# A change to a kernel

A Trainium2 kernel in Tile. Each change is traced through the code before it is run; then its result is given, and at the end why.

## The inputs

From the reference program:

~~~python
D_MODEL = 1024
BATCH = 1
SEQ = 256
DEPTH = 1
ATTN_HEADS = 6
ATTN_HEAD_DIM = 64
ATTN_WIDTH = ATTN_HEADS * ATTN_HEAD_DIM
MOBA_BLOCK = 256
MOBA_TOPK = 3
MOBA_QUERY_CHUNK = 64
SSD_HEADS = 6
SSD_HEAD_DIM = 64
SSD_WIDTH = SSD_HEADS * SSD_HEAD_DIM
SSD_GROUPS = 2
SSD_STATE = 128
SSD_CONV = 4
SSD_CHUNK = 128
XBC_WIDTH = SSD_WIDTH + 2 * SSD_GROUPS * SSD_STATE
POOL_WINDOWS = (2, 4, 8, 16)
POOL_GROUPS = len(POOL_WINDOWS)
POOL_GROUP_DIM = 64
POOL_WIDTH = POOL_GROUPS * POOL_GROUP_DIM
MIX_WIDTH = ATTN_WIDTH + SSD_WIDTH + POOL_WIDTH
IN_PROJ_WIDTH = 3 * ATTN_WIDTH + SSD_WIDTH + XBC_WIDTH + SSD_HEADS + POOL_WIDTH
FFN_HIDDEN = ((8 * D_MODEL // 3 + 255) // 256) * 256
NORM_EPS = 1e-6
NEG_INF = -1e30
CTX_LEN = 256
GRID_W = 64
N_HEADS = 8
HEAD_DIM = 64
D_ATTN = N_HEADS * 2 * HEAD_DIM
D_HYENA = D_MODEL
SHORT_CONV = 3
FILTER_EMB = 33
FILTER_ORDER = 64
DECAY_TARGET = 1e-2
FAST_DECAY_PCT = 0.3
SLOW_DECAY_PCT = 1.5
D_FF = 2816
ROPE_THETA = 10000.0
def setup_inputs(seed=0):
    out = dict(first_inputs(seed))
    for name, value in second_inputs(seed + 1).items():
        if name != "x":
            out[name + "_2"] = value
    return out
def setup_inputs(seed=0):
    import zlib
    import numpy as np
    out = dict(_drawn_inputs(seed))
    spreads = {}
    factors = {'conv_b': 3.688,
     'b_ada_2': 3.528,
     'norm_g_2': 4.758,
     'hy_conv_b_2': 8.0,
     'filt_b1_2': 6.502,
     'filt_b2_2': 5.885,
     'filt_b3_2': 4.794,
     'filt_freq_2': 8.0,
     'lambda_k1_2': 8.0,
     'subln_g_2': 8.0}
    for name, (base, spread) in spreads.items():
        noise = np.random.default_rng([zlib.crc32(name.encode()), seed]).standard_normal(out[name].shape)
        drawn = base * np.exp(spread * noise) if base else spread * noise
        out[name] = jnp.asarray(drawn.astype(out[name].dtype))
    for name, factor in factors.items():
        out[name] = (out[name] * factor).astype(out[name].dtype)
    return out
~~~

## The kernel

This version passes the check below. Parts that the changes do not touch are left out, as marked.

~~~python
import math
from contextlib import ExitStack
import numpy as np
import concourse.bass as bass
import concourse.tile as tile
import concourse.bacc as bacc
from concourse import mybir
from concourse.bass_utils import run_bass_kernel_spmd
F32 = mybir.dt.float32
F32R = mybir.dt.float32r
I32 = mybir.dt.int32
AF = mybir.ActivationFunctionType
OP = mybir.AluOpType
AX = mybir.AxisListType
T = 256
DM = 1024
HID1 = 2816
HID2 = 2816
EPS = 1e-6
# ... lines 20 to 38 left out
    def add(self, name, n):
        self.at[name] = (self.n, n)
        self.n += n
# ... lines 42 to 50 left out
def rows(v):
    v = np.asarray(v).reshape(1, -1)
    return np.broadcast_to(v, (128, v.shape[1]))
def pad128(v):
    out = np.zeros((128, 1), np.float32)
    out[:v.shape[0], 0] = v
    return out
# ... lines 58 to 66 left out
    for p0, n in groups:
# ... lines 68 to 70 left out
GRP1 = groups_of(HID1 // 256, 4)
GRP2 = groups_of(HID2 // 256, 4)
def const_tables():
# ... lines 74 to 140 left out
    dec = np.exp(arg.astype(np.float64)).astype(f32)
    t["decay"] = dec.reshape(2, 128, DM).transpose(1, 0, 2)
    return {k: np.ascontiguousarray(v.astype(np.float32)) for k, v in t.items()}
def prep(i):
    a = {}
    g = {k: np.asarray(v) for k, v in i.items()}
    a["x"] = np.ascontiguousarray(kblocks(g["x"][0].T))
    a["ctx"] = np.ascontiguousarray(kblocks(g["ctx_2"][0].T))
    p = {
        "norm_mix": cols(g["norm_mix"]), "norm_ffn": cols(g["norm_ffn"]),
        "norm_final": cols(g["norm_final"]), "norm_g": cols(g["norm_g_2"]), "b_ada": cols(g["b_ada_2"]),
# ... lines 152 to 159 stand in the diff
    a["params"] = np.ascontiguousarray(np.concatenate([p[k] for k in PARAMS.at], axis=1))
    a["cc"] = np.ascontiguousarray(np.stack([g["c_2"].reshape(-1), g["c_ctx_2"].reshape(-1)]))
    w_in = g["w_in"][0]
    colsel = np.concatenate([np.arange(WIN_START[n] + 128 * j, WIN_START[n] + 128 * j + 128) for n, j in WIN_BLOCKS])
    a["w_in"] = chunked(w_in[:, colsel])
    a["w_v0"] = np.ascontiguousarray(kblocks(w_in[:, 768:1024]))
    a["w_v1"] = np.ascontiguousarray(kblocks(np.concatenate([w_in[:, 1024:1152], w_in[:, 2432:2438]], axis=1)))
# ... lines 167 to 172 left out
    a["w_gu"] = chunked(g["w_gate_up"][0])
    a["w_dn"] = down_groups(g["w_down"][0], GRP1)
    a["w_ada"] = np.ascontiguousarray(g["w_ada_2"][0].T.reshape(72, 128, DM))
    for s in range(2):
        a[f"w_fi{s}"] = chunked(g["w_ff_in_2"][0, s])
        a[f"w_fo{s}"] = down_groups(g["w_ff_out_2"][0, s], GRP2)
    a["w_in2"] = chunked(g["w_in_2"][0])
    a["w_hy"] = chunked(g["w_hy_out_2"][0])
    a["w_da"] = chunked(g["w_da_out_2"][0])
# ... lines 182 to 189 stand in the diff
    nc = tc.nc
    V, S, P, PE = nc.vector, nc.scalar, nc.gpsimd, nc.tensor
    dbg = dbg or {}
    cst = ctx.enter_context(tc.tile_pool(name="cst", bufs=1))
    wp = ctx.enter_context(tc.tile_pool(name="wp", bufs=1))
    big = ctx.enter_context(tc.tile_pool(name="big", bufs=1))
    tmp = ctx.enter_context(tc.tile_pool(name="tmp", bufs=1))
    psp = ctx.enter_context(tc.tile_pool(name="psp", bufs=1, space=bass.MemoryType.PSUM))
    NB8 = 13
    def view(t, shape):
# ... lines 200 to 205 left out
        elif len(shape) == 4:
            v = v.rearrange("p (a b c) -> p a b c", a=shape[1], b=shape[2])
        elif len(shape) == 5:
            v = v.rearrange("p (a b c d) -> p a b c d", a=shape[1], b=shape[2], c=shape[3])
        return v
    def new(pool, cap, shape, dt, name, tag, bufs):
        return view(pool.tile([128, cap], dt, name=name, tag=tag, bufs=bufs), shape)
    def s8(name, shape, dt=F32):
        return new(big, 2048, shape, dt, name, "s8", NB8)
    def t2(name, shape, dt=F32):
# ... lines 216 to 221 stand in the diff
        return new(psp, 512, shape, F32, name, "mm", 4)
    def sm_ps(name, shape):
        return new(psp, 512, shape, F32, name, "sm", 4)
    def show(name, ap):
        if name in dbg:
            nc.sync.dma_start(dbg[name], ap)
    def f(ap):
        return ap.bitcast(F32)
    prm = cst.tile([128, PARAMS.n], F32, name="prm")
    nc.sync.dma_start(prm, A["params"])
    def pc(name, j=0, n=1):
        o, _ = PARAMS.at[name]
        return prm[:, o + j:o + j + n]
# ... lines 235 to 237 left out
    ident = cst.tile([128, 128], F32, name="ident")
# ... lines 239 to 247 left out
    ones = cst.tile([128, 128], F32, name="ones")
    V.memset(ones, 1.0)
    def split(src, hi, lo):
        S.copy(hi, src)
        V.tensor_tensor(lo, src, f(hi), op=OP.subtract)
    def chunk(src, kb, w):
        raw = new(wp, 2048, [128, kb, w], F32, "raw", "raw", 3)
        nc.sync.dma_start(raw, src)
        h0 = (kb + 1) // 2
        his, los = [], []
        for a, b in ((0, h0), (h0, kb)):
            hi = new(wp, 1024, [128, b - a, w], F32R, "whi", "whi", 4)
            lo = new(wp, 1024, [128, b - a, w], F32R, "wlo", "wlo", 4)
            split(raw[:, a:b], hi, lo)
            his.append(hi)
            los.append(lo)
        def get(k, c0, c1):
            i, kk = (0, k) if k < h0 else (1, k - h0)
            return his[i][:, kk, c0:c1], los[i][:, kk, c0:c1]
        return get
    def flat(name, off, kb, w=CHUNK):
        src = A[name]
# ... lines 270 to 273 left out
        PE.matmul(ps, wh, xh, start=first, stop=False)
        PE.matmul(ps, wh, xl, start=False, stop=False)
        PE.matmul(ps, wl, xh, start=False, stop=last)
# ... lines 277 to 279 left out
    def tm_block(ps, get, w, hh, hl, tb, ks):
        t0 = tb * 128
        for n, k in enumerate(ks):
            wh, wl = get(k, 0, w)
            xh, xl = hh(k)[:, t0:t0 + 128], hl(k)[:, t0:t0 + 128]
            PE.matmul(ps, xh, wh, start=n == 0, stop=False)
            PE.matmul(ps, xh, wl, start=False, stop=False)
            PE.matmul(ps, xl, wh, start=False, stop=n == len(ks) - 1)
    def kb_of(t):
        return lambda k: t[:, k, :]
    def rsqrt(y, m, n):
        mh = tiny("mh", [128, n])
        q = tiny("nq", [128, n])
        V.tensor_scalar(y.bitcast(I32), m.bitcast(I32), -0.5, 1597463007.0, op0=OP.mult, op1=OP.add)
        V.tensor_scalar(mh, m, -0.5, None, op0=OP.mult)
        for _ in range(3):
            V.tensor_tensor(q, y, y, op=OP.mult)
            V.tensor_tensor(q, q, mh, op=OP.mult)
            V.scalar_tensor_tensor(y, q, 1.5, y, op0=OP.add, op1=OP.mult)
    class Stat:
        def __init__(self, nm):
# ... lines 301 to 319 stand in the diff
            rsqrt(r, m, 2)
            return r
    def bcast_tok(r):
        ps = sm_ps("rb", [128, T])
        for j in range(2):
            b = t1("rbc", [128, 128])
            V.tensor_copy(b, r[:, j:j + 1].to_broadcast([128, 128]))
            PE.matmul(ps[:, j * 128:j * 128 + 128], b, ident, start=True, stop=True)
        return ps
    def norm_apply(src, rb, gcol, shift, hh, hl):
        for b in range(8):
            t = t1("nt", [128, T])
            V.scalar_tensor_tensor(t, src[:, b], gcol(b), rb, op0=OP.mult, op1=OP.mult)
            if shift is None:
                S.copy(hh[:, b], t)
                V.tensor_tensor(hl[:, b], t, f(hh[:, b]), op=OP.subtract)
            else:
                S.activation(hh[:, b], t, AF.Identity, bias=shift(b))
                V.scalar_tensor_tensor(hl[:, b], t, shift(b), f(hh[:, b]), op0=OP.add, op1=OP.subtract)
    def pair_new(nm):
        return s8(nm + "h", [128, 8, T], F32R), s8(nm + "l", [128, 8, T], F32R)
# ... lines 341 to 343 left out
    rb = bcast_tok(st.rstd())
    hh, hl = pair_new("hx")
    norm_apply(x, rb, lambda b: pc("norm_mix", b), None, hh, hl)
    K8 = list(range(8))
    HH, HL = kb_of(hh), kb_of(hl)
# ... lines 349 to 353 left out
    modc = cst.tile([128, 40], F32, name="modc")
    def wada(name, shape):
        return new(tmp, DM, shape, F32, name, "wada", 3)
    def ada(j0, j1):
        for c in range(j0, j1):
            w = wada("wada", [128, DM])
            nc.gpsimd.dma_start(w, A["w_ada"][c])
            if c < 40:
                jk = wada("jk", [128, DM])
                V.scalar_tensor_tensor(jk, w, 1.0, cc[:, 1], op0=OP.mult, op1=OP.mult, accum_out=modc[:, c:c + 1])
            V.scalar_tensor_tensor(w, w, 1.0, cc[:, 0], op0=OP.mult, op1=OP.mult, accum_out=mod[:, c:c + 1])
    xc = s8("xc", [128, 7, T])
    qk1 = s8("qk1", [128, 6, T])
# ... lines 367 to 374 stand in the diff
            src = ps[:, j]
            if nm == "xbc":
                t = t1("cv", [128, T])
                S.activation(t, src, AF.Identity, bias=pc("conv_b", i), scale=pc("conv_w", 3 * 7 + i))
                for k in range(3):
                    d = 3 - k
                    V.scalar_tensor_tensor(t[:, d:], src[:, :T - d], pc("conv_w", k * 7 + i), t[:, d:],
                                           op0=OP.mult, op1=OP.add)
                S.activation(xc[:, i], t, AF.Silu)
            elif nm == "q":
                S.mul(qk1[:, i], src, 0.125)
            elif nm == "k":
                S.copy(qk1[:, 3 + i], src)
            elif nm == "p":
                S.copy(pl[:, i, 16:], src)
            else:
                S.activation(z1[:, i], src, AF.Silu)
    def win_chunk(c):
        get = chunk(A["w_in"][c], 8, 256)
        ps = mm_ps("win", [128, 2, T])
# ... lines 395 to 420 stand in the diff
    S.activation(ab, ab, AF.Exp)
    den = tiny("den", [128, 2, 6])
    V.tensor_scalar(den, ab, 2.0, None, op0=OP.add)
    V.reciprocal(den, den)
    V.tensor_tensor(ab, ab, den, op=OP.mult)
    s2_ = tiny("s2", [128, 2, 6])
    V.tensor_tensor(s2_, ab, ab, op=OP.mult)
    pol = tiny("pol", [128, 2, 6])
    V.tensor_scalar(pol, s2_, 2.0 / 17, 2.0 / 15, op0=OP.mult, op1=OP.add)
    for kk in (13, 11, 9, 7, 5, 3, 1):
        V.tensor_tensor(pol, pol, s2_, op=OP.mult)
        V.tensor_scalar(pol, pol, 2.0 / kk, None, op0=OP.add)
    V.tensor_tensor(pol, pol, ab, op=OP.mult)
    dt = tiny("dt", [128, 2, 6])
    V.scalar_tensor_tensor(dt, dtr, 0.0, pol, op0=OP.max, op1=OP.add)
    al = tiny("al", [128, 6])
    S.activation(al, pc("a_log", 0, 6), AF.Exp)
    dta = tiny("dta", [128, 2, 6])
    V.scalar_tensor_tensor(dta, dt, -1.0, bc6(al), op0=OP.mult, op1=OP.mult)
    ps = sm_ps("acu", [128, 2, 6])
    for c in range(2):
        PE.matmul(ps[:, c], tri, dta[:, c], start=True, stop=True)
    acum = tiny("acum", [128, 2, 6])
    V.tensor_copy(acum, ps)
    ps = sm_ps("tot", [128, 6])
    PE.matmul(ps, ones, dta[:, 0], start=True, stop=True)
# ... lines 447 to 454 stand in the diff
            PE.transpose(ps[:, 2 * b:2 * b + 2].rearrange("p a c -> p (a c)"), xc[:, b, c * 128:c * 128 + 128], ident)
        V.tensor_tensor(xdt[c], ps, dt[:, c, :, None].to_broadcast([128, 6, 64]), op=OP.mult)
    V.tensor_tensor(xdd, xdt[0], dend[:, :, None].to_broadcast([128, 6, 64]), op=OP.mult)
    ps = sm_ps("bT", [128, 2, 128])
    for g in range(2):
        PE.transpose(ps[:, g], xc[:, 3 + g, 0:128], ident)
    bT = t1("bT", [128, 2, 128])
    S.copy(bT, ps)
    ps = sm_ps("stt", [128, 6, 64])
# ... lines 464 to 479 stand in the diff
            h = 2 * b + hh_
            g = h // 3
            o = 64 * hh_
            psa = sm_ps("psa", [128, 2, 128])
            for c in range(2):
# ... lines 485 to 532 stand in the diff
            h = 2 * b + hh_
            o = 64 * hh_
            sc = sm_ps("sc", [128, 3, 128])
            PE.matmul(sc[:, 0], qk1[o:o + 64, b, 0:128], qk1[o:o + 64, 3 + b, 0:128], start=True, stop=True)
            PE.matmul(sc[:, 1:3].rearrange("p a c -> p (a c)"), qk1[o:o + 64, b, 128:256], qk1[o:o + 64, 3 + b, :],
                      start=True, stop=True)
            sm = t2("sm", [128, 3, 128])
# ... lines 540 to 542 left out
            nm = tiny("nm", [128, 2])
            V.tensor_reduce(nm[:, 0:1], sm[:, 0], axis=AX.X, op=OP.max, negate=True)
            V.tensor_reduce(nm[:, 1:2], sm[:, 1:3].rearrange("p a c -> p (a c)"), axis=AX.X, op=OP.max, negate=True)
            ssum = tiny("ssum", [128, 2])
            S.activation(sm[:, 0], sm[:, 0], AF.Exp, bias=nm[:, 0:1], accum_out=ssum[:, 0:1])
            S.activation(sm[:, 1:3].rearrange("p a c -> p (a c)"), sm[:, 1:3].rearrange("p a c -> p (a c)"), AF.Exp,
                         bias=nm[:, 1:2], accum_out=ssum[:, 1:2])
            V.reciprocal(ssum, ssum)
            V.tensor_scalar(sm[:, 0], sm[:, 0], ssum[:, 0:1], None, op0=OP.mult)
            V.tensor_scalar(sm[:, 1:3], sm[:, 1:3], ssum[:, 1:2], None, op0=OP.mult)
            pt = sm_ps("pt", [128, 3, 128])
            for i in range(3):
                PE.transpose(pt[:, i], sm[:, i], ident)
            PT = t2("PT", [128, 3, 128])
            S.copy(PT, pt)
            PE.matmul(po[o:o + 64, :], v1[:, 0, h * 64:h * 64 + 64], PT[:, 0:2].rearrange("p a c -> p (a c)"),
# ... lines 559 to 572 stand in the diff
    V.tensor_tensor(A0[:, :, D], pl[:, :, D], pl[:, :, sh(1)], op=OP.add)
    V.tensor_tensor(A1[64:128, 0, D], A0[64:128, 0, D], A0[64:128, 0, sh(2)], op=OP.add)
    V.tensor_tensor(A1[:, 1, D], A0[:, 1, D], A0[:, 1, sh(2)], op=OP.add)
    V.tensor_copy(A1[0:64, 0, D], A0[0:64, 0, D])
    V.tensor_tensor(A0[:, 1, D], A1[:, 1, D], A1[:, 1, sh(4)], op=OP.add)
    V.tensor_tensor(A1[64:128, 1, D], A0[64:128, 1, D], A0[64:128, 1, sh(8)], op=OP.add)
    V.tensor_copy(A1[0:64, 1, D], A0[0:64, 1, D])
    V.tensor_tensor(A1[:, :, D], A1[:, :, D], pinv, op=OP.mult)
    V.tensor_tensor(A1[:, :, D], A1[:, :, D], pl[:, :, D], op=OP.subtract)
    for b in range(2):
        ps = sm_ps("pp", [128, T])
        PE.matmul(ps, pw[:, b], A1[:, b, D], start=True, stop=True)
# ... lines 585 to 589 left out
    CH, CL = kb_of(ch), kb_of(cl)
    for c in range(4):
        get = chunk(A["w_out"][c], 8, 256)
        ps = mm_ps("wo", [128, 2, T])
# ... lines 594 to 597 left out
    show("x1", x)
    rb = bcast_tok(st.rstd())
    hh, hl = pair_new("hf")
    norm_apply(x, rb, lambda b: pc("norm_ffn", b), None, hh, hl)
# ... lines 602 to 614 stand in the diff
        C2 = float(np.float32(int((2 * math.pi - C1) * 2 ** 20) / 2 ** 20))
# ... lines 616 to 698 stand in the diff
                fm_block(pg[:, ob], ga, ob * 128, SH, SL, K8)
            pu = mm_ps("pu", [128, 2, T])
            for ob in range(2):
# ... lines 702 to 717 stand in the diff
                return (lambda k: s_["hid"][k // 4][:, (k // 2) % 2, 0, k % 2],
                        lambda k: s_["hid"][k // 4][:, (k // 2) % 2, 1, k % 2])
            def dn(ss, c):
                get = chunk(flat(wdn, off + c * kb * 128 * 256, kb), kb, 256)
                for s_ in ss:
                    h_, l_ = gh(s_)
                    ps = mm_ps("pd", [128, 2, T])
                    for ob in range(2):
                        fm_block(ps[:, ob], get, ob * 128, h_, l_, list(range(kb)))
                    s_["sink"](ps, c, gi == 0, last)
            if last and tail:
                for s_ in streams:
                    for c in range(4):
                        dn([s_], c)
                    s_["done"]()
            else:
                for c in range(4):
                    dn(streams, c)
                if last:
                    for s_ in streams:
                        s_["done"]()
            off += kb * 128 * DM
            if hook:
                hook(gi)
    st1 = Stat("x")
    def sink1(ps, c, first, last):
# ... lines 744 to 747 left out
    def ada_next(n):
        j0, j1 = acc_[0], acc_[0] + n
        if n == 0:
            return
        ada(j0, j1)
        acc_[0] = j1
# ... lines 754 to 762 stand in the diff
        return lambda b: t[:, b:b + 1]
    def sh_col(m_, k):
        return lambda b: m_[:, 8 * k + b:8 * k + b + 1]
    def g_col(nm, m_, k, g_, half):
        t = cst.tile([128, 8], F32, name=nm)
        V.scalar_tensor_tensor(t, m_[:, 8 * k:8 * k + 8], 0.5 if half else 1.0, pc("norm_g", 8 * g_, 8),
                               op0=OP.mult, op1=OP.mult)
# ... lines 770 to 781 stand in the diff
        V.scalar_tensor_tensor(x[:, b], x[:, b], pc("norm_final", b), rb, op0=OP.mult, op1=OP.mult)
        if b % 2:
            stx.add(x[:, b - 1:b + 1])
    show("xs", x)
    rb = bcast_tok(stx.rstd())
    hh, hl = pair_new("h0")
    norm_apply(x, rb, a_col("Ax0", mod, 1, 0), sh_col(mod, 0), hh, hl)
    def post_norm(nm, acc, stat, cg, res, nstat):
        rb_ = bcast_tok(stat.rstd())
        for b in range(8):
            t = t1("pn", [128, T])
            V.scalar_tensor_tensor(t, acc[:, b], cg(b), rb_, op0=OP.mult, op1=OP.mult)
# ... lines 794 to 796 left out
    def ff_stream(nm, hh_, hl_, m_, gate, gpost, res, nstat):
        acc = s8("fo" + nm, [128, 8, T])
        stat = Stat(nm)
        def sink(ps, c, first, last):
            d = acc[:, 2 * c:2 * c + 2]
            if first:
                S.copy(d, ps)
            else:
                V.tensor_tensor(d, d, ps, op=OP.add)
            if last:
                stat.add(d)
        def done():
            cg = g_col("cg" + nm + str(gate), m_, gate, gpost, True)
            post_norm(nm, acc, stat, cg, res, nstat)
# ... lines 811 to 817 stand in the diff
    hh, hl = pair_new("hm")
    norm_apply(x, rb, a_col("Ax2", mod, 4, 2), sh_col(mod, 3), hh, hl)
    rb = bcast_tok(st2c.rstd())
    hch, hcl = pair_new("hmc")
    norm_apply(cx, rb, a_col("Ac2", modc, 4, 2), sh_col(modc, 3), hch, hcl)
    HH, HL, CHH, CHL = kb_of(hh), kb_of(hl), kb_of(hch), kb_of(hcl)
    lam = tiny("lam", [128, 2])
    lj = t1("lj", [128, 64])
    for i in range(2):
        V.scalar_tensor_tensor(lj, pc("lam", 128 * i, 64), 1.0, pc("lam", 128 * i + 64, 64), op0=OP.mult, op1=OP.mult,
                               accum_out=lam[:, i:i + 1])
    S.activation(lam, lam, AF.Exp)
    nlam = cst.tile([128, 1], F32, name="nlam")
    V.scalar_tensor_tensor(nlam, lam[:, 0:1], -1.0, lam[:, 1:2], op0=OP.mult, op1=OP.add)
    V.tensor_scalar(nlam, nlam, LAM_INIT, None, op0=OP.subtract)
    sg = cst.tile([128, 128], F32, name="sg8")
    V.tensor_scalar(sg, pc("subln", 0, 128), 1.0 - LAM_INIT, None, op0=OP.mult)
    def rotate(dst, src):
# ... lines 836 to 838 left out
        V.tensor_tensor(dst, src, rope[:, None, 0, :].to_broadcast([128, 2, T]), op=OP.mult)
        V.tensor_tensor(dst, dst, sw, op=OP.add)
    qf = s8("qf", [128, 8, T])
    kx = s8("kx", [128, 8, T])
    kc = s8("kc", [128, 8, T])
    vx = s8("vx", [128, 2, DM])
    vc = s8("vc", [128, 2, DM])
    for c in range(4):
        get = chunk(A["w_in2"][12 + c], 8, 256)
        ps = mm_ps("pq", [128, 2, T])
        for ob in range(2):
            fm_block(ps[:, ob], get, ob * 128, HH, HL, K8)
# ... lines 851 to 857 stand in the diff
            fm_block(ps[:, ob], get, ob * 128, HH, HL, K8)
        t = t2("qs", [128, 2, T])
        S.copy(t, ps)
        rotate(kx[:, 2 * c:2 * c + 2], t)
        ps = mm_ps("pkc", [128, 2, T])
# ... lines 863 to 881 stand in the diff
                qs = slice(qb * 128, qb * 128 + 128)
                pts = []
                nm = tiny("nm", [128, 2])
                sm2 = tiny("sm2", [128, 2])
                for mp in range(2):
                    r_ = slice(64 * mp, 64 * mp + 64)
                    sc = sm_ps("dsc", [128, 512])
                    PE.matmul(sc[:, 0:256], qf[r_, h, qs], kx[r_, h, :], start=True, stop=True)
                    PE.matmul(sc[:, 256:512], qf[r_, h, qs], kc[r_, h, :], start=True, stop=True)
                    V.tensor_reduce(nm[:, mp:mp + 1], sc, axis=AX.X, op=OP.max, negate=True)
                    e = t2("e", [128, 512])
                    S.activation(e, sc, AF.Exp, bias=nm[:, mp:mp + 1], accum_out=sm2[:, mp:mp + 1])
# ... lines 894 to 910 left out
                S.activation(jk, po, AF.Square, accum_out=ss[:, c:c + 1])
        V.tensor_scalar(ss, ss, 1.0 / 128, EPS, op0=OP.mult, op1=OP.add)
        rr = tiny("rr", [128, 8])
        rsqrt(rr, ss, 8)
        for h2 in range(2):
            ps = sm_ps("oT", [128, 2, T])
            for hi_ in range(2):
                hl_ = 2 * h2 + hi_
                h = 4 * hg + hl_
                for qb in range(2):
                    c = hl_ * 2 + qb
                    V.scalar_tensor_tensor(o[:, qb, h], o[:, qb, h], rr[:, c:c + 1], sg, op0=OP.mult, op1=OP.mult)
# ... lines 923 to 930 stand in the diff
        S.activation(dst, src, AF.Identity, bias=pc("hy_b", blk), scale=pc("hy_w", 24 + blk))
        V.scalar_tensor_tensor(dst[:, 1:], src[:, :T - 1], pc("hy_w", blk), dst[:, 1:], op0=OP.mult, op1=OP.add)
        V.scalar_tensor_tensor(dst[:, :T - 1], src[:, 1:], pc("hy_w", 48 + blk), dst[:, :T - 1],
                               op0=OP.mult, op1=OP.add)
    def hy_chunk(c):
        get = chunk(A["w_in2"][c], 8, 256)
        ps = mm_ps("pz", [128, 2, T])
        for ob in range(2):
            fm_block(ps[:, ob], get, ob * 128, HH, HL, K8)
        return ps
    for c in range(4):
        ps = hy_chunk(4 + c)
        for ob in range(2):
            conv3(u[:, 2 * c + ob], ps[:, ob], 8 + 2 * c + ob)
        ps = hy_chunk(8 + c)
# ... lines 946 to 950 left out
        ps = hy_chunk(c)
# ... lines 952 to 956 left out
    tf = tb8[:, 0:1024].rearrange("p (a b) -> p a b", a=2)
# ... lines 958 to 961 left out
    for tb in range(2):
# ... lines 963 to 968 left out
    for qc in range(4):
        cs = slice(qc * 256, qc * 256 + 256)
# ... lines 971 to 983 left out
        V.tensor_tensor(ta, pim, KB, op=OP.mult)
        V.tensor_tensor(sp[:, 0:2], sp[:, 0:2], ta, op=OP.subtract)
        V.tensor_tensor(sp[:, 2:4], pre, KB, op=OP.mult)
        tb_ = t2("tb", [128, 2, 256])
# ... lines 988 to 990 left out
        for c in range(2):
            blk = 2 * qc + c
            ps = sm_ps("yfm", [128, T])
            for i in range(4):
                PE.matmul(ps, sp[:, i, c * 128:c * 128 + 128], ti[:, i], start=i == 0, stop=i == 3)
            t = t1("yt", [128, T])
            S.activation(t, ps, AF.Copy, scale=fs[:, blk:blk + 1])
            V.scalar_tensor_tensor(t, u[:, blk], pc("hy_bias", blk), t, op0=OP.mult, op1=OP.add)
# ... lines 999 to 1005 stand in the diff
    for i, base in ((0, 28), (1, 24)):
        for c in range(4):
            get = chunk(A["w_in2"][base + c], 8, 256)
            ps = mm_ps("pgt", [128, 2, T])
            for ob in range(2):
                fm_block(ps[:, ob], get, ob * 128, HH, HL, K8)
            S.activation(th[i][:, 2 * c:2 * c + 2], ps, AF.Tanh, scale=0.5)
    for c in range(4):
        get = chunk(A["w_da"][c], 8, 256)
        ps = mm_ps("pda", [128, 2, T])
# ... lines 1016 to 1018 left out
        V.scalar_tensor_tensor(d, d, 1.0, ps, op0=OP.add, op1=OP.mult)
# ... lines 1020 to 1022 left out
        ps = mm_ps("phy", [128, 2, T])
# ... lines 1024 to 1026 left out
        V.scalar_tensor_tensor(d, d, 1.0, ps, op0=OP.add, op1=OP.mult)
# ... lines 1028 to 1035 left out
        ps = mm_ps("pwo", [128, 2, T])
# ... lines 1037 to 1043 left out
    rb = bcast_tok(st3.rstd())
    hh, hl = pair_new("h1")
# ... lines 1046 to 1049 left out
def kernel(**inputs):
    arrays = prep(inputs)
    nc = bacc.Bacc("TRN2", target_bir_lowering=False, num_devices=1)
    A = {}
    feed = {}
    for k, v in arrays.items():
        nm = "in_" + k + "_dram"
        A[k] = nc.dram_tensor(nm, v.shape, F32, kind="ExternalInput").ap()
# ... lines 1058 to 1064 left out
~~~

## The check

Each version is built for the chip and then run in the instruction-level simulator with its race detector on. The run must end, and the outputs must be finite and agree with the reference within bounds. A version can fail by a data race, a semaphore race, a deadlock, NaN or inf, wrong values, a read of memory that it has not written, or a refusal by the build. The simulator fills memory that was never written with NaN and refuses most reads of bytes that still belong to an earlier tile. Tile gives a tile its slot at its first write; tiles of one tag take their slots in the order in which the code first writes them, while other ready work may be reordered; a deadlock over slots is found when the kernel is built.

## Change 1, to the kernel above

~~~diff
--- before.py
+++ after.py
@@ -152,8 +152,8 @@
         "conv_w": cols(g["conv_w"]), "conv_b": cols(g["conv_b"]), "ssd_norm": cols(g["ssd_norm"]),
         "pool_scale": cols(g["pool_scale"]), "d_skip": cols(np.repeat(g["d_skip"].reshape(-1), 64)),
         "hy_w": cols(g["hy_conv_w_2"]), "hy_b": cols(g["hy_conv_b_2"]), "hy_bias": cols(g["hy_bias_2"]),
-        "fb1": pad128(g["filt_b1_2"][0]), "fb2": pad128(g["filt_b2_2"][0]), "fb3": pad128(g["filt_b3_2"][0]),
-        "ffreq": pad128(g["filt_freq_2"][0]), "dt_bias": rows(g["dt_bias"]), "a_log": rows(g["a_log"]),
+        "fb1": pad128(g["filt_b1_2"][0]), "fb2": pad128(g["filt_b2_2"][0]), "fb3": pad128(np.tile(g["filt_b3_2"][0], 2)),
+        "ffreq": pad128(np.tile(g["filt_freq_2"][0], 2)), "dt_bias": rows(g["dt_bias"]), "a_log": rows(g["a_log"]),
         "lam": rows(np.concatenate([g["lambda_q1_2"], g["lambda_k1_2"], g["lambda_q2_2"], g["lambda_k2_2"]], axis=1)),
         "subln": rows(g["subln_g_2"]),
     }
@@ -182,8 +182,8 @@
     a["w_o"] = chunked(g["w_o_2"][0])
     a["fw1"] = np.ascontiguousarray(g["filt_w1_2"][0])
     a["fw2"] = np.ascontiguousarray(g["filt_w2_2"][0])
-    a["fw3"] = np.ascontiguousarray(g["filt_w3_2"][0])
-    a["fw4"] = np.ascontiguousarray(g["filt_w4_2"][0])
+    a["fw3"] = np.ascontiguousarray(np.concatenate([g["filt_w3_2"][0]] * 2, axis=1))
+    a["fw4"] = np.ascontiguousarray(np.concatenate([g["filt_w4_2"][0][:, :DM], g["filt_w4_2"][0][:, DM:]], axis=0))
     a.update(const_tables())
     return a
 def body(ctx, tc, A, out, dbg=None):
@@ -216,6 +216,8 @@
         return new(tmp, 512, shape, dt, name, "t2", 8)
     def t1(name, shape, dt=F32):
         return new(tmp, 256, shape, dt, name, "t1", 6)
+    def stat_acc(name):
+        return new(tmp, 256, [128, T], F32, name, "stat", 2)
     def tiny(name, shape):
         return new(tmp, 16, shape, F32, name, "tiny", 16)
     def mm_ps(name, shape):
@@ -301,19 +303,18 @@
             self.acc = None
             self.nm = nm
         def add(self, src):
+            sq = t2("sq" + self.nm, [128, 2, T])
+            S.activation(sq, src, AF.Square)
             if self.acc is None:
-                self.acc = t2("ac" + self.nm, [128, 2, T])
-                S.activation(self.acc, src, AF.Square)
+                self.acc = stat_acc("ac" + self.nm)
+                V.tensor_tensor(self.acc, sq[:, 0], sq[:, 1], op=OP.add)
             else:
-                sq = t2("sq" + self.nm, [128, 2, T])
-                S.activation(sq, src, AF.Square)
-                V.tensor_tensor(self.acc, self.acc, sq, op=OP.add)
+                V.tensor_tensor(self.acc, self.acc, sq[:, 0], op=OP.add)
+                V.tensor_tensor(self.acc, self.acc, sq[:, 1], op=OP.add)
         def rstd(self, n=DM):
             ps = sm_ps("st", [128, 2])
             for j in range(2):
-                for i in range(2):
-                    PE.matmul(ps[:, j:j + 1], self.acc[:, i, j * 128:j * 128 + 128], ones[:, 0:1],
-                              start=i == 0, stop=i == 1)
+                PE.matmul(ps[:, j:j + 1], self.acc[:, j * 128:j * 128 + 128], ones[:, 0:1], start=True, stop=True)
             m = tiny("m", [128, 2])
             V.tensor_scalar(m, ps, 1.0 / n, EPS, op0=OP.mult, op1=OP.add)
             r = tiny("r", [128, 2])
@@ -367,8 +368,9 @@
     vz1 = s8("vz1", [128, 6 * T])
     v1 = vz1[:, 0:768].rearrange("p (b c) -> p b c", b=2)
     z1 = vz1[:, 768:1536].rearrange("p (b c) -> p b c", b=3)
-    pl = s8("pl", [128, 2, 16 + T])
-    V.memset(pl[:, :, 0:16], 0.0)
+    plm = s8("plm", [128, 3, 2, 16 + T])
+    pl = plm[:, 0]
+    V.memset(plm[:, :, :, 0:16], 0.0)
     dtr = tiny("dtr", [128, 2, 6])
     def evac_win(ps, items):
         for j, (nm, i) in enumerate(items):
@@ -395,26 +397,20 @@
         for ob in range(2):
             fm_block(ps[:, ob], get, ob * 128, HH, HL, K8)
         evac_win(ps, WIN_BLOCKS[2 * c:2 * c + 2])
-    for c in range(2):
-        win_chunk(c)
-    getv = chunk(A["w_v1"], 8, 134)
-    ps = mm_ps("pv1", [128, 2, 134])
-    for tb in range(2):
-        tm_block(ps[:, tb], getv, 134, HH, HL, tb, K8)
-    S.copy(v1[:, :, 256:384], ps[:, :, 0:128])
-    V.tensor_copy(dtr, ps[:, :, 128:134])
-    getv = chunk(A["w_v0"], 8, 256)
-    win_chunk(2)
-    ps = mm_ps("pv0", [128, 2, 256])
-    for tb in range(2):
-        tm_block(ps[:, tb], getv, 256, HH, HL, tb, K8)
-    S.copy(v1[:, :, 0:256], ps)
-    for c in range(3, 9):
-        win_chunk(c)
-    ch, cl = pair_new("cat")
+    def v_chunk(nm, w):
+        getv = chunk(A[nm], 8, w)
+        ps = mm_ps("p" + nm, [128, 2, w])
+        for tb in range(2):
+            tm_block(ps[:, tb], getv, w, HH, HL, tb, K8)
+        return ps
     def bc6(ap):
         return ap[:, None, :].to_broadcast([128, 2, 6])
-    V.tensor_tensor(dtr, dtr, bc6(pc("dt_bias", 0, 6)), op=OP.add)
+    for c in range(3):
+        win_chunk(c)
+    ps = v_chunk("w_v1", 134)
+    S.copy(v1[:, :, 256:384], ps[:, :, 0:128])
+    V.tensor_tensor(dtr, ps[:, :, 128:134], bc6(pc("dt_bias", 0, 6)), op=OP.add)
+    win_chunk(3)
     ab = tiny("ab", [128, 2, 6])
     V.tensor_scalar(ab, dtr, -1.0, None, op0=OP.mult)
     V.tensor_tensor(ab, ab, dtr, op=OP.min)
@@ -447,8 +443,11 @@
     dend = tiny("dend", [128, 6])
     V.tensor_tensor(dend, ps, acum[:, 0], op=OP.subtract)
     S.activation(dend, dend, AF.Exp)
-    xdt = t2("xdt0", [128, 6, 64]), t2("xdt1", [128, 6, 64])
-    xdd = t2("xdd", [128, 6, 64])
+    ssb = s8("ssb", [128, 2048])
+    xdt = [ssb[:, 384 * i:384 * i + 384].rearrange("p (a b) -> p a b", a=6) for i in range(2)]
+    xdd = ssb[:, 768:1152].rearrange("p (a b) -> p a b", a=6)
+    prev = ssb[:, 1152:1536].rearrange("p (a b) -> p a b", a=6)
+    GT = ssb[:, 1536:2048].rearrange("p (a b) -> p a b", a=4)
     for c in range(2):
         ps = sm_ps("xT", [128, 6, 64])
         for b in range(3):
@@ -464,16 +463,13 @@
     for g in range(2):
         PE.matmul(ps[:, 3 * g:3 * g + 3].rearrange("p a c -> p (a c)"), bT[:, g],
                   xdd[:, 3 * g:3 * g + 3].rearrange("p a c -> p (a c)"), start=True, stop=True)
-    prev = t2("prev", [128, 6, 64])
     S.copy(prev, ps)
     ps = sm_ps("G", [128, 4, 128])
     for g in range(2):
         for c in range(2):
             PE.matmul(ps[:, 2 * g + c], xc[:, 3 + g, c * 128:c * 128 + 128], xc[:, 5 + g, c * 128:c * 128 + 128],
                       start=True, stop=True)
-    GT = t2("GT", [128, 4, 128])
     S.copy(GT, ps)
-    ys = s8("ys", [128, 3, T])
     for b in range(3):
         psy = sm_ps("psy", [128, T])
         for hh_ in range(2):
@@ -485,48 +481,23 @@
                 db = t1("db", [128, 128])
                 V.tensor_copy(db, dta[:, c, h:h + 1].to_broadcast([128, 128]))
                 PE.matmul(psa[:, c], db, tri, start=True, stop=True)
-            ea = t1("ea", [128, 128])
-            S.activation(ea, psa[:, 1], AF.Exp)
-            cea = t1("cea", [128, 128])
-            V.tensor_tensor(cea, ea, xc[:, 5 + g, 128:256], op=OP.mult)
-            M = t1("M", [128, 2, 128])
+            M = t2("M", [128, 3, 128])
+            S.activation(M[:, 2], psa[:, 1], AF.Exp)
+            V.tensor_tensor(M[:, 2], M[:, 2], xc[:, 5 + g, 128:256], op=OP.mult)
             for c in range(2):
                 V.scalar_tensor_tensor(M[:, c], psa[:, c], acum[:, c, h:h + 1], smask, op0=OP.subtract, op1=OP.add)
-            S.activation(M, M, AF.Exp)
-            V.tensor_tensor(M, M, GT[:, 2 * g:2 * g + 2], op=OP.mult)
+            S.activation(M[:, 0:2], M[:, 0:2], AF.Exp)
+            V.tensor_tensor(M[:, 0:2], M[:, 0:2], GT[:, 2 * g:2 * g + 2], op=OP.mult)
             PE.matmul(psy[o:o + 64, 0:128], xdt[0][:, h], M[:, 0], start=True, stop=True)
             PE.matmul(psy[o:o + 64, 128:256], xdt[1][:, h], M[:, 1], start=True, stop=False)
-            PE.matmul(psy[o:o + 64, 128:256], prev[:, h], cea, start=False, stop=True)
-        V.scalar_tensor_tensor(ys[:, b], xc[:, b], pc("d_skip", b), psy, op0=OP.mult, op1=OP.add)
-    V.tensor_tensor(ys, ys, z1, op=OP.mult)
-    gsel = cst.tile([128, 3, 2], F32, name="gsel")
-    V.memset(gsel, 0.0)
-    V.memset(gsel[:, 0, 0:1], 1.0)
-    V.memset(gsel[0:64, 1, 0:1], 1.0)
-    V.memset(gsel[64:128, 1, 1:2], 1.0)
-    V.memset(gsel[:, 2, 1:2], 1.0)
-    sq = wada("ysq", [128, 3, T])
-    S.activation(sq, ys, AF.Square)
-    ps = sm_ps("gst", [128, 2, 2])
-    for tb in range(2):
-        for b in range(3):
-            PE.matmul(ps[:, tb], sq[:, b, tb * 128:tb * 128 + 128], gsel[:, b], start=b == 0, stop=b == 2)
-    m = tiny("m", [128, 2, 2])
-    V.tensor_scalar(m, ps, 1.0 / 192, EPS, op0=OP.mult, op1=OP.add)
-    r = tiny("r", [128, 2, 2])
-    rsqrt(r.rearrange("p a b -> p (a b)"), m.rearrange("p a b -> p (a b)"), 4)
-    rbs = []
-    for tb in range(2):
-        RB = t2("RB", [128, 2, 192])
-        V.tensor_copy(RB, r[:, tb, :, None].to_broadcast([128, 2, 192]))
-        rbs.append(RB.rearrange("p a b -> p (a b)"))
-    for b in range(3):
-        ps = sm_ps("rbg", [128, T])
-        for tb in range(2):
-            PE.matmul(ps[:, tb * 128:tb * 128 + 128], rbs[tb][:, b * 128:b * 128 + 128], ident, start=True, stop=True)
-        t = t1("nt", [128, T])
-        V.scalar_tensor_tensor(t, ys[:, b], pc("ssd_norm", b), ps, op0=OP.mult, op1=OP.mult)
-        split(t, ch[:, 3 + b], cl[:, 3 + b])
+            PE.matmul(psy[o:o + 64, 128:256], prev[:, h], M[:, 2], start=False, stop=True)
+        V.scalar_tensor_tensor(xc[:, b], xc[:, b], pc("d_skip", b), psy, op0=OP.mult, op1=OP.add)
+    win_chunk(4)
+    win_chunk(5)
+    win_chunk(6)
+    ps = v_chunk("w_v0", 256)
+    S.copy(v1[:, :, 0:256], ps)
+    ch, cl = pair_new("cat")
     for b in range(3):
         po = sm_ps("po", [128, T])
         for hh_ in range(2):
@@ -559,14 +530,44 @@
                       start=True, stop=False)
             PE.matmul(po[o:o + 64, 128:256], v1[:, 1, h * 64:h * 64 + 64], PT[:, 2], start=False, stop=True)
         split(po, ch[:, b], cl[:, b])
-    pinv = new(tmp, 512, [128, 2, T], F32, "pinv", "pinv", 1)
+    win_chunk(7)
+    win_chunk(8)
+    gsel = cst.tile([128, 3, 2], F32, name="gsel")
+    V.memset(gsel, 0.0)
+    V.memset(gsel[:, 0, 0:1], 1.0)
+    V.memset(gsel[0:64, 1, 0:1], 1.0)
+    V.memset(gsel[64:128, 1, 1:2], 1.0)
+    V.memset(gsel[:, 2, 1:2], 1.0)
+    ys = z1
+    sq = wada("ysq", [128, 3, T])
+    for b in range(3):
+        V.tensor_tensor(ys[:, b], xc[:, b], z1[:, b], op=OP.mult)
+        S.activation(sq[:, b], ys[:, b], AF.Square)
+    ps = sm_ps("gst", [128, 2, 2])
+    for tb in range(2):
+        for b in range(3):
+            PE.matmul(ps[:, tb], sq[:, b, tb * 128:tb * 128 + 128], gsel[:, b], start=b == 0, stop=b == 2)
+    m = tiny("m", [128, 2, 2])
+    V.tensor_scalar(m, ps, 1.0 / 192, EPS, op0=OP.mult, op1=OP.add)
+    r = tiny("r", [128, 2, 2])
+    rsqrt(r.rearrange("p a b -> p (a b)"), m.rearrange("p a b -> p (a b)"), 4)
+    rbs = []
+    for tb in range(2):
+        RB = t2("RB", [128, 2, 192])
+        V.tensor_copy(RB, r[:, tb, :, None].to_broadcast([128, 2, 192]))
+        rbs.append(RB.rearrange("p a b -> p (a b)"))
+    for b in range(3):
+        ps = sm_ps("rbg", [128, T])
+        for tb in range(2):
+            PE.matmul(ps[:, tb * 128:tb * 128 + 128], rbs[tb][:, b * 128:b * 128 + 128], ident, start=True, stop=True)
+        t = t1("nt", [128, T])
+        V.scalar_tensor_tensor(t, ys[:, b], pc("ssd_norm", b), ps, op0=OP.mult, op1=OP.mult)
+        split(t, ch[:, 3 + b], cl[:, 3 + b])
+    pinv = t2("pinv", [128, 2, T])
     nc.gpsimd.dma_start(pinv, A["pinv"])
     pw = cst.tile([128, 2, 128], F32, name="pw")
     nc.gpsimd.dma_start(pw, A["pool_w"])
-    pm = s8("pm", [128, 2, 2, 16 + T])
-    A0, A1 = pm[:, 0], pm[:, 1]
-    V.memset(A0[:, :, 0:16], 0.0)
-    V.memset(A1[:, :, 0:16], 0.0)
+    A0, A1 = plm[:, 1], plm[:, 2]
     D = slice(16, 16 + T)
     def sh(n):
         return slice(16 - n, 16 + T - n)
@@ -602,13 +603,13 @@
     kscr = nc.dram_tensor("kscr", [128, 5, DM], F32, kind="Internal").ap()
     fs = cst.tile([128, 8], F32, name="fsum")
     def hyena_filter():
-        zf = new(tmp, 512, [33, T], F32, "zf", "pinv", 1)
+        zf = t1("zf", [33, T])
         nc.gpsimd.dma_start(zf, A["zfeat"])
-        fw = tmp.tile([64, 3, 64], F32, name="fw", tag="fw", bufs=1)
+        fw = t1("fw", [64, 4, 64])
         nc.gpsimd.dma_start(fw[0:33, 0], A["fw1"])
         nc.gpsimd.dma_start(fw[:, 1], A["fw2"])
-        nc.gpsimd.dma_start(fw[:, 2], A["fw3"])
-        fw4 = s8("fw4", [64, 2 * DM])
+        nc.gpsimd.dma_start(fw[:, 2:4].rearrange("p a b -> p (a b)"), A["fw3"])
+        fw4 = wada("fw4", [128, DM])
         nc.gpsimd.dma_start(fw4, A["fw4"])
         cur, kk = zf, 33
         C1 = 6.28125
@@ -616,83 +617,74 @@
         C3 = float(2 * math.pi - C1 - C2)
         MAGIC = 12582912.0
         for l in range(3):
-            ps = sm_ps("fm", [64, T])
-            PE.matmul(ps, fw[0:kk, l], cur[0:kk], start=True, stop=True)
-            y = t1("fy", [64, T])
-            V.tensor_scalar(y, ps, pc(("fb1", "fb2", "fb3")[l])[0:64], pc("ffreq")[0:64], op0=OP.add, op1=OP.mult)
-            n = t1("fn", [64, T])
+            M_ = 128 if l == 2 else 64
+            wl_ = fw[0:kk, 2:4].rearrange("p a b -> p (a b)") if l == 2 else fw[0:kk, l]
+            ps = sm_ps("fm", [M_, T])
+            PE.matmul(ps, wl_, cur[0:kk], start=True, stop=True)
+            y = t1("fy", [M_, T])
+            V.tensor_scalar(y, ps, pc(("fb1", "fb2", "fb3")[l])[0:M_], pc("ffreq")[0:M_], op0=OP.add, op1=OP.mult)
+            n = t1("fn", [M_, T])
             V.tensor_scalar(n, y, 1.0 / (2 * math.pi), MAGIC, op0=OP.mult, op1=OP.add)
             V.tensor_scalar(n, n, MAGIC, None, op0=OP.subtract)
             for cst_ in (C1, C2, C3):
                 V.scalar_tensor_tensor(y, n, -cst_, y, op0=OP.mult, op1=OP.add)
             V.tensor_scalar(y, y, 3.1415925, -3.1415925, op0=OP.min, op1=OP.max)
-            nx = t1("fx", [64, T])
+            nx = t1("fx", [M_, T])
             S.activation(nx, y, AF.Sin)
             cur, kk = nx, 64
-        dec = s8("dec", [128, 2, DM])
-        nc.gpsimd.dma_start(dec, A["decay"])
-        fsm = s8("fsm", [128, 2, DM])
-        fdf = s8("fdf", [128, 2, DM])
         tf = s8("tf", [128, 2, 512 + 256])
         nc.gpsimd.dma_start(tf[:, :, 0:512], A["dftf"])
         nc.gpsimd.dma_start(tf[:, :, 512:768], A["dftk"])
-        fab = s8("fab", [128, 2, DM])
-        for tb in range(2):
-            for hf in range(2):
-                cs = slice(hf * 512, hf * 512 + 512)
-                pf = sm_ps("pf", [128, 512])
-                PE.matmul(pf, cur[:, tb * 128:tb * 128 + 128], fw4[:, hf * 512:hf * 512 + 512], start=True, stop=True)
-                pb = sm_ps("pb", [128, 512])
-                PE.matmul(pb, cur[:, tb * 128:tb * 128 + 128], fw4[:, DM + hf * 512:DM + hf * 512 + 512],
-                          start=True, stop=True)
-                a = t2("fa", [128, 512])
-                b = t2("fb", [128, 512])
-                V.tensor_tensor(a, pf, dec[:, tb, cs], op=OP.mult)
-                V.tensor_tensor(b, pb, dec[:, tb, cs], op=OP.mult)
-                if tb == 0:
-                    V.memset(b[0:1, :], 0.0)
-                V.tensor_tensor(fsm[:, tb, cs], a, b, op=OP.add)
-                V.tensor_tensor(fdf[:, tb, cs], a, b, op=OP.subtract)
-                S.activation(a, a, AF.Abs)
-                S.activation(b, b, AF.Abs)
-                V.tensor_tensor(fab[:, tb, cs], a, b, op=OP.add)
-        psn = sm_ps("psn", [128, 8])
-        for c in range(8):
-            for tb in range(2):
-                PE.matmul(psn[:, c:c + 1], fab[:, tb, c * 128:c * 128 + 128], ones[:, 0:1], start=tb == 0, stop=tb == 1)
-        V.tensor_scalar(fs, psn, EPS, None, op0=OP.add)
-        V.reciprocal(fs, fs)
         for hf in range(2):
             cs = slice(hf * 512, hf * 512 + 512)
+            fsd = s8("fsd", [128, 2, 2, 512])
+            fab = []
+            for tb in range(2):
+                dec = t2("dec", [128, 512])
+                nc.gpsimd.dma_start(dec, A["decay"][:, tb, cs])
+                pf = sm_ps("pf", [128, 512])
+                PE.matmul(pf, cur[0:64, tb * 128:tb * 128 + 128], fw4[0:64, cs], start=True, stop=True)
+                pb = sm_ps("pb", [128, 512])
+                PE.matmul(pb, cur[64:128, tb * 128:tb * 128 + 128], fw4[64:128, cs], start=True, stop=True)
+                a = t2("fa", [128, 512])
+                V.tensor_tensor(a, pf, dec, op=OP.mult)
+                V.tensor_tensor(dec, pb, dec, op=OP.mult)
+                if tb == 0:
+                    V.memset(dec[0:1, :], 0.0)
+                V.tensor_tensor(fsd[:, 0, tb], a, dec, op=OP.add)
+                V.tensor_tensor(fsd[:, 1, tb], a, dec, op=OP.subtract)
+                S.activation(a, a, AF.Abs)
+                S.activation(dec, dec, AF.Abs)
+                V.tensor_tensor(a, a, dec, op=OP.add)
+                fab.append(a)
+            psn = sm_ps("psn", [128, 4])
+            for c in range(4):
+                for tb in range(2):
+                    PE.matmul(psn[:, c:c + 1], fab[tb][:, c * 128:c * 128 + 128], ones[:, 0:1],
+                              start=tb == 0, stop=tb == 1)
+            fsh = fs[:, 4 * hf:4 * hf + 4]
+            V.tensor_scalar(fsh, psn, EPS, None, op0=OP.add)
+            V.reciprocal(fsh, fsh)
             for o in range(4):
                 ps = sm_ps("ks", [128, 512])
-                mms = []
+                lt = (tf[:, :, 0:128], tf[:, :, 128:256], tf[:, :, 512:640], tf[:, :, 384:512])[o]
                 for tb in range(2):
-                    if o < 2:
-                        mms.append((tf[:, tb, o * 128:o * 128 + 128], fsm[:, tb, cs]))
-                    elif o == 2:
-                        mms.append((tf[:, tb, 512:640], fdf[:, tb, cs]))
-                    else:
-                        mms.append((tf[:, tb, 384:512], fdf[:, tb, cs]))
-                for n, (l_, r_) in enumerate(mms):
-                    PE.matmul(ps, l_, r_, start=n == 0, stop=n == len(mms) - 1)
+                    PE.matmul(ps, lt[:, tb], fsd[:, o // 2, tb], start=tb == 0, stop=tb == 1)
                 kt = t2("kt", [128, 512])
                 S.copy(kt, ps)
                 nc.gpsimd.dma_start(kscr[:, o, cs], kt)
                 if o == 0:
-                    kd = t2("kd", [128, 512])
-                    V.tensor_copy(kd, kt)
                     ps = sm_ps("ke", [128, 512])
                     for tb in range(2):
-                        PE.matmul(ps, tf[:, tb, 640:768], fsm[:, tb, cs], start=tb == 0, stop=tb == 1)
-                    V.tensor_copy(kd[0:1], ps[0:1])
-                    nc.gpsimd.dma_start(kscr[:, 4, cs], kd)
+                        PE.matmul(ps, tf[:, tb, 640:768], fsd[:, 0, tb], start=tb == 0, stop=tb == 1)
+                    V.tensor_copy(kt[0:1], ps[0:1])
+                    nc.gpsimd.dma_start(kscr[:, 4, cs], kt)
     hyena_filter()
     show("fs", fs)
     def up_pair(streams, wname, npairs, p, hid, q):
         ga = chunk(A[wname][p], 8, 256)
         ua = chunk(A[wname][npairs + p], 8, 256)
-        for s_ in streams:
+        for s_ in (streams[::-1] if p == 0 else streams):
             SH, SL = s_["h"]
             pg = mm_ps("pg", [128, 2, T])
             for ob in range(2):
@@ -702,16 +694,20 @@
                 fm_block(pu[:, ob], ua, ob * 128, SH, SL, K8)
             a = t2("sg", [128, 2, T])
             S.activation(a, pg, AF.Silu)
-            V.tensor_tensor(a, a, pu, op=OP.mult)
+            ins = V.tensor_tensor(a, a, pu, op=OP.mult)
             t = s_["hid"][q // 2]
             split(a, t[:, q % 2, 0], t[:, q % 2, 1])
-    def ffn(streams, wup, wdn, npairs, groups, hook=None, tail=False):
+        return ins
+    def ffn(streams, wup, wdn, npairs, groups, each=None, hook=None, tail=False):
         off = 0
         for gi, (p0, n) in enumerate(groups):
             for s_ in streams:
                 s_["hid"] = [s8("hid", [128, 2, 2, 2, T], F32R) for _ in range((n + 1) // 2)]
             for q in range(n):
-                up_pair(streams, wup, npairs, p0 + q, None, q)
+                ins = up_pair(streams, wup, npairs, p0 + q, None, q)
+                if each:
+                    with tc.issue_after(ins.ins):
+                        each(p0 + q)
             last = gi == len(groups) - 1
             kb = 2 * n
             def gh(s_):
@@ -754,9 +750,6 @@
         V.tensor_tensor(mod[:, j0:j1], mod[:, j0:j1], pc("b_ada", j0, n), op=OP.add)
         if j1 <= 40:
             V.tensor_tensor(modc[:, j0:j1], modc[:, j0:j1], pc("b_ada", j0, n), op=OP.add)
-    ffn([dict(h=(kb_of(hh), kb_of(hl)), sink=sink1, done=lambda: None)], "w_gu", "w_dn", HID1 // 256, GRP1,
-        lambda gi: ada_next((8, 8, 0)[gi]))
-    show("x2", x)
     def a_col(nm, m_, sc_, g_):
         t = cst.tile([128, 8], F32, name=nm)
         V.scalar_tensor_tensor(t, m_[:, 8 * sc_:8 * sc_ + 8], 1.0, pc("norm_g", 8 * g_, 8), op0=OP.add, op1=OP.mult)
@@ -770,12 +763,16 @@
         return lambda b: t[:, b:b + 1]
     cx = s8("ctx", [128, 8, T])
     nc.gpsimd.dma_start(cx, A["ctx"])
-    stc = Stat("c")
-    for b in range(4):
-        stc.add(cx[:, 2 * b:2 * b + 2])
-    rb = bcast_tok(stc.rstd())
     hch, hcl = pair_new("hc")
-    norm_apply(cx, rb, a_col("Ac0", modc, 1, 0), sh_col(modc, 0), hch, hcl)
+    def ctx_norm():
+        stc = Stat("c")
+        for b in range(4):
+            stc.add(cx[:, 2 * b:2 * b + 2])
+        rb_ = bcast_tok(stc.rstd())
+        norm_apply(cx, rb_, a_col("Ac0", modc, 1, 0), sh_col(modc, 0), hch, hcl)
+    ffn([dict(h=(kb_of(hh), kb_of(hl)), sink=sink1, done=lambda: None)], "w_gu", "w_dn", HID1 // 256, GRP1,
+        each=lambda p: ada_next(2 if p < 8 else 0), hook=lambda gi: ctx_norm() if gi == 1 else None)
+    show("x2", x)
     rb = bcast_tok(st1.rstd())
     stx = Stat("x")
     for b in range(8):
@@ -811,7 +808,7 @@
         return dict(h=(kb_of(hh_), kb_of(hl_)), sink=sink, done=done)
     st2x, st2c = Stat("x"), Stat("c")
     ffn([ff_stream("x", hh, hl, mod, 2, 1, x, st2x), ff_stream("c", hch, hcl, modc, 2, 1, cx, st2c)],
-        "w_fi0", "w_fo0", HID2 // 256, GRP2, lambda gi: ada_next((12, 12, 0)[gi]), tail=True)
+        "w_fi0", "w_fo0", HID2 // 256, GRP2, each=lambda p: ada_next(4 if p < 6 else (7, 7, 6, 6, 6)[p - 6]), hook=None, tail=True)
     show("xs1", x)
     show("cs1", cx)
     rb = bcast_tok(st2x.rstd())
@@ -851,7 +848,7 @@
         t = t2("qs", [128, 2, T])
         S.mul(t, ps, 0.125)
         rotate(qf[:, 2 * c:2 * c + 2], t)
-    for c in range(4):
+    def k_proj(c):
         get = chunk(A["w_in2"][16 + c], 8, 256)
         ps = mm_ps("pk", [128, 2, T])
         for ob in range(2):
@@ -863,19 +860,16 @@
         for ob in range(2):
             fm_block(ps[:, ob], get, ob * 128, CHH, CHL, K8)
         S.copy(kc[:, 2 * c:2 * c + 2], ps)
-    for c in range(4):
+    def v_proj(c):
         get = chunk(A["w_in2"][20 + c], 8, 256)
         for (a, b, d) in ((HH, HL, vx), (CHH, CHL, vc)):
             ps = mm_ps("pv", [128, 2, 256])
             for tb in range(2):
                 tm_block(ps[:, tb], get, 256, a, b, tb, K8)
             S.copy(d[:, :, c * 256:c * 256 + 256], ps)
-    show("qf", qf)
-    show("kc", kc)
-    show("vc", vc)
     o = s8("o", [128, 2, 8, 128])
     oh, ol = pair_new("oo")
-    for hg in range(2):
+    def heads(hg):
         ss = tiny("ss", [128, 8])
         for h in range(4 * hg, 4 * hg + 4):
             for qb in range(2):
@@ -923,8 +917,12 @@
                     PE.transpose(ps[:, hi_, qb * 128:qb * 128 + 128], o[:, qb, h], ident)
             h = 4 * hg + 2 * h2
             split(ps, oh[:, h:h + 2], ol[:, h:h + 2])
+    for hg in range(2):
+        for c in (2 * hg, 2 * hg + 1):
+            k_proj(c)
+            v_proj(c)
+        heads(hg)
     show("oh", f(oh))
-    ada_next(16)
     u = s8("u", [128, 8, T])
     x0 = s8("x0", [128, 8, T])
     def conv3(dst, src, blk):
@@ -999,7 +997,6 @@
             V.tensor_tensor(t, t, x0[:, blk], op=OP.mult)
             split(t, yh[:, blk], yl[:, blk])
     show("yh", f(yh))
-    ada_next(16)
     show("mod", mod)
     show("modc", modc)
     th = [s8("thd", [128, 8, T]), s8("thh", [128, 8, T])]
~~~

### Trace

1. Hunks in order.
- `prep`: `fb3` and `ffreq` tiled to 128 rows; `fw3` becomes [64,128], `fw4` [128,1024].
- New `stat_acc`, tag "stat", 2 slots of 256 floats; `Stat` folds two squares into [128,T].
- `pl` becomes plane 0 of `plm` [128,3,2,272].
- Window chunks are reordered around the SSD part; `v_chunk` is new; `ssb` (s8) holds xdt, xdd, prev and GT; `M` moves to t2.
- `ys` moves onto `z1`; the gated norm moves after the attention; `pinv` moves to t2; `A0`/`A1` are planes 1 and 2 of `plm`.
- Filter: `zf`, `fw` in t1, `fw4` in "wada", `fsd` per half, `kt` reused for row 4.
- `up_pair` reverses streams at p 0 and returns `ins`; `ffn` gains `each`.
- The context load moves ahead of the first FFN and the context norm into it; `ada_next` counts change.
- K/V projections interleave with `heads(hg)`; two `ada_next(16)` calls disappear.

2. Filter shapes. `np.concatenate([...[:, :DM], ...[:, DM:]], axis=0)` gives 128 x 1024, matching `wada("fw4", [128, DM])`. `fw` is [64,4,64] = 256 floats, exactly the t1 cap. In layer 2, `wl_` is [64,128] against `cur[0:64]`, so `ps` has M_ = 128 rows whose upper half repeats the lower. `fb3` and `ffreq` are read as `[0:M_]`, filled by the tiling. Then `pb` takes `cur[64:128]` with `fw4[64:128]`: both operands start at partition 64, and the weights there are the second DM columns, as before. `pf` and `pb` use different row tiles; does a bank collide? Each is its own `sm_ps` tile of 512 floats, one full bank, so the row-tile collision that the Trainium skill's PSUM page warns of does not arise.

3. Can t1 lock up in the filter? First writes run zf, fw, fy0, fn0, fx0, fy1, fn1, fx1, fy2, fn2, fx2. `fw` lives until layer 2's matmul. When fn1 is written, zf has had its last read (layer 0), and fy0 and fn0 are dead too. Slots come from a free pool, so fw may stay. At most fw, the last fx, fy and fn are needed, four of six.

4. Filter body, hf 0 then hf 1. `dec` arrives by DMA before `V.tensor_tensor(dec, pb, dec)`; one PSUM input only. tb 0 zeroes `dec[0:1]`, as `b` was. `fab` holds two t2 tiles; with dec and kt this stays below 8. `lt` for o = 0..3 takes columns 0, 128, 512 and 384, and `fsd[:, o // 2, tb]` gives sum, sum, difference, difference: the old pairing. `fsh` writes columns 0:4 then 4:8, covering `fs`. Is row 4 still correct with `kt` reused? `nc.gpsimd.dma_start(kscr[:, o, cs], kt)` reads kt before `V.tensor_copy(kt[0:1], ps[0:1])`; that is a tracked write-after-read, so the DMA's completion is waited for. The old `kd` held the same values.

5. Statistics. Could two "stat" slots be too few? In the second FFN with `tail`, order is stat x, its `rstd`, st2x, stat c, its `rstd`, st2c. Live at once: st2x with stat c, then st2x with st2c: two. st2x is then read for hm and st2c for hmc before any later one. In the first FFN stc ends with its own `rstd` at gi 1, while st1's accumulations belong to `sink1`, whose body is left out; even if both are live that is two. Per token the sum covers both blocks, and `rstd` contracts 128 partitions once with `start=True, stop=True`. This closes.

6. Window order. The SSD part now runs after chunks 0 to 3, eight blocks, and needs all seven xbc blocks; attention runs after chunk 6, fourteen blocks, and needs 7 + 3 + 3 = 13. `WIN_BLOCKS` itself is left out. The counts fit an order xbc, then q and k, then z and p, and the rest of z and p is read only after chunks 7 and 8. `v1` columns 256:384 and 0:256 are both filled before attention. `dtr` is written whole from `ps[:, :, 128:134]`.

7. SSD storage. `ssb`: 384 + 384 + 384 + 384 + 512 = 2048, with GT at 1536:2048, four planes of 128; no overlap. `M` [128,3,128] = 384 of 512: plane 2 gets the exponential, then the C factor; planes 0:2 get mask, exponential and GT before the matmuls. `xc[:, b]` is overwritten in place after its transposes; later heads read only blocks 5 and 6 and their own b. `ys[:, b]` overwrites `z1[:, b]` elementwise, and the square follows. All are tracked accesses.

8. Pool. `V.memset(plm[:, :, :, 0:16], 0.0)` zeroes all three halos; the pool lines write D before reading it, and reads at 16-n with n up to 8 stay within halo plus data. 3*2*272 = 1632, under 2048. s8 here: x (if s8), cc, hx pair, xc, qk1, vz1, plm, ssb, cat pair = 11.

9. Modulation counts. FFN 1: p 0..7 give 2 each = 16. FFN 2: six times 4 = 24, reaching 40, then 7+7+6+6+6 = 32, reaching 72. Before: 16 + 24 + 16 + 16 = 72. No step straddles 40 (36 to 40, then 40 to 47), so `if j1 <= 40` still adds the modc bias to all. `ctx_norm` at gi 1 needs modc columns 0:16, complete after p 7 (groups 4, 4, 3). Column group 2 (16:24) is needed in `done()`, after all p. `n == 0` returns with no instruction. The `issue_after` edges run from later Vector work to an earlier Vector instruction, so by themselves they close no cycle.

10. FFN slots. FFN 1: x, cc, hf pair, cx, two hids, hc pair = 9, next hids 11. FFN 2: x, cx, cc, four inputs, four hids, two accumulators = 13; a further hid waits for group 0's down product, which does not need it. Reversal at p 0 swaps first writes of two hids.

11. Attention slots. hmc now lives through hg 1's projections. Live: x, hm pair, hmc pair, qf, kx, kc, vx, vc, o, oo pair = 13, equal to `NB8`. Does cx make 14? Its last printed use is the `norm_apply` for hmc, so it is released. Even a fourteenth would hold back only the oo split at the end of heads(0), while the remaining projections do not read oo. Data: c = 0, 1 write kx and kc blocks 0:4 and vx, vc columns 0:512, which is heads 0..3; hg 1 writes the rest before heads(1).

12. Space. Removed: pinv 2048 and fw 768 bytes; added stat 2 x 1024 = 2048. The total shrinks. Names: `a_col`, `sh_col` and `ada_next` precede the first FFN call. The final `ffn` call is left out; its positional arguments cannot be checked.

13. No fault was found. The riskiest new access is the s8 tag filled to all 13 slots in attention; it closes because the 13 live tiles fit the 13 slots. Residual doubt lies in `WIN_BLOCKS` and the last FFN call. The forecast is a pass.

Verdict before the run: it passes the check (chance of passing: 83 in 100).

### Result

The version passed the check.

## Why change 1 passed

A near version read memory that it had not written, or went out of bounds:

~~~text
RuntimeError: Attempt to read data for sbuf tensor mod_166 (id: 36) accessed memory that's uninitialized
~~~

From that version to this one:

~~~diff
--- before.py
+++ after.py
@@ -809,5 +809,5 @@
     st2x, st2c = Stat("x"), Stat("c")
     ffn([ff_stream("x", hh, hl, mod, 2, 1, x, st2x), ff_stream("c", hch, hcl, modc, 2, 1, cx, st2c)],
-        "w_fi0", "w_fo0", HID2 // 256, GRP2, each=lambda p: ada_next(3 if p < 8 else 4), hook=None, tail=True)
+        "w_fi0", "w_fo0", HID2 // 256, GRP2, each=lambda p: ada_next(4 if p < 6 else (7, 7, 6, 6, 6)[p - 6]), hook=None, tail=True)
     show("xs1", x)
     show("cs1", cx)
~~~

The change removes both late `ada_next(16)` calls, so the two FFN calls must produce all 72 columns of `mod` (`a["w_ada"]` has 72 chunks). This is where it could most easily break. FFN 1 gives 2 columns for each p from 0 to 7, 16 in all. In FFN 2 the line `each=lambda p: ada_next(4 if p < 6 else (7, 7, 6, 6, 6)[p - 6])` gives 24 + 32 = 56, so the total is 72. A step ends exactly on 40, so `if j1 <= 40` still adds the bias to all of `modc`.

The near version had `ada_next(3 if p < 8 else 4)`: 24 + 12 = 36, and 16 + 36 = 52. Columns 52 to 71 were never written, and the message names `mod_166` as uninitialized. Only that line differs between the versions. The read that failed is not printed; likely it is a modulation column used by the norm before the last FFN (`pair_new("h1")`) or by that FFN, whose lines are left out. The deciding rule comes from the check's text and the message: unwritten memory is NaN, and most reads of it are refused. The count comes from the code.

On a chip. No chip run of this version is shown, and a pass in the simulator leaves that open.

The trace in hindsight. The forecast was right. Step 9 decided it: it counted 16 + 24 + 32 = 72 against the old 16 + 24 + 16 + 16 and checked the crossing at 40. Recounted, both hold. Step 13 named the 13 slots in attention as the riskiest place, while the near version's fault lay in step 9's count. Step 6 rested on `WIN_BLOCKS`, step 5 partly on the body of `sink1`, and step 12 on the last FFN call, all left out; the pass settles these doubts for the simulator. Step 11's fourteenth tile is a case that no run shows.

To carry over. When a change moves the production of a buffer's columns from separate calls into a per-iteration hook, add up the columns over every trip and compare the total with the buffer's width and with any boundary that the code tests.
